# A change to a kernel

A Trainium2 kernel in Tile for eight cores. Each change is traced through the code before it is run; then its result is given, and at the end why.

## The inputs

From the reference program:

~~~python
D_MODEL = 1024
BATCH = 1
SEQ = 1024
DEPTH = 1
CHUNK = 64
N_META = 16
D_MIX = D_MODEL
D_LRU = D_MIX // 2
D_ATT = D_MIX - D_LRU
N_ATT_HEADS = 4
ATT_VDIM = D_ATT // N_ATT_HEADS
ATT_QKDIM = ATT_VDIM // 2
D_QK = N_ATT_HEADS * 2 * ATT_QKDIM
ROT_DIM = ATT_QKDIM // 4
ROPE_THETA = 500000.0
N_LRU_BLOCKS = 8
LRU_BLOCK = D_LRU // N_LRU_BLOCKS
CONV_W = 4
LRU_C = 8.0
Q_BLOCK = 128
EPS = 1e-6
SUBLN_EPS = 1e-5
D_IN = 2 * D_QK + D_ATT + D_ATT + D_LRU + D_LRU
kernel_name = "hybrid_diffattn_rglru_meta_chunk_causal"
_first_inputs = setup_float32
_narrow_inputs = setup_float32
~~~

The reference program's inputs, by name, type and shape, before any split over the cores:

~~~text
x: bfloat16 [1, 1024, 1024]
meta_tokens: bfloat16 [16, 1024]
norm_w: bfloat16 [1, 1024]
w_in: bfloat16 [1, 1024, 3072]
conv_w: bfloat16 [1, 4, 512]
conv_b: bfloat16 [1, 512]
w_rgate: bfloat16 [1, 8, 64, 64]
b_rgate: bfloat16 [1, 512]
w_igate: bfloat16 [1, 8, 64, 64]
b_igate: bfloat16 [1, 512]
lru_L: bfloat16 [1, 512]
lambda_q1: bfloat16 [1, 64]
lambda_k1: bfloat16 [1, 64]
lambda_q2: bfloat16 [1, 64]
lambda_k2: bfloat16 [1, 64]
subln_w: bfloat16 [1, 128]
w_out: bfloat16 [1, 1024, 1024]
final_norm_w: bfloat16 [1024]
~~~

## The kernel

This version passes the check below. Lines that stand in the diff are not repeated here, as marked.

~~~python
import numpy as np
import concourse.bass as bass
import concourse.tile as tile
from concourse import mybir
from concourse.libnrt import PhysicalAddress, get_dma_mask_from_physical, logical_to_physical_core_id
AF = mybir.ActivationFunctionType
OP = mybir.AluOpType
AX = mybir.AxisListType
BF = mybir.dt.bfloat16
F32 = mybir.dt.float32
EIGHT = ("core_a", "core_b", "hbm")
LAM_INIT = 0.2
EPS = 1e-6
SUBLN_EPS = 1e-5
T = 1040
H = 528
BIG = -1.0e30
def input_shard_spec():
    return {
        "x": (None, EIGHT, None),
        "conv_w": (None, None, EIGHT),
        "conv_b": (None, EIGHT),
        "w_rgate": (None, EIGHT, None, None),
        "b_rgate": (None, EIGHT),
        "w_igate": (None, EIGHT, None, None),
        "b_igate": (None, EIGHT),
        "lru_L": (None, EIGHT),
    }
def _bf16(a):
# ... lines 30 to 44 stand in the diff
    ang = pos[:, None] * inv[None, :].astype(np.float32)
    cos, sin = np.cos(ang).T, np.sin(ang).T
    return np.stack([np.concatenate([cos, cos]), np.concatenate([sin, sin])], axis=1)
def kernel(tc, ins, outs):
    nc = tc.nc
    groups = [list(range(8))]
    pid = nc.partition_id()
# ... lines 52 to 57 stand in the diff
    w_in, w_out = ins["w_in"], ins["w_out"]
    PE, ACT, DVE = mybir.EngineType.PE, mybir.EngineType.Activation, mybir.EngineType.DVE
    with tc.sbuf_pool(name="sb", bufs=1) as sb, \
         tc.psum_pool(name="ps", bufs=1) as ps, \
         nc.allow_non_contiguous_dma(reason="small vectors"):
        order = tc.manual_schedule(engines={PE, ACT, DVE})
        order.__enter__()
        def S(shape, dt, name, bufs=None):
            if bufs is None:
                return sb.tile(shape, dt, name=name)
            return sb.tile(shape, dt, name=name, tag=name, bufs=bufs)
        def big(shape=(128, 1024), dt=F32):
# ... lines 70 to 158 stand in the diff
        nc.gpsimd.tensor_copy(out=fw[0:1, 0:1], in_=wg[0:1, 0, 0:1])
        wol = w_out[0, 512:1024, :].rearrange("(r s c) f -> r c s f", r=8, s=4)
        for r in range(8):
            nc.sync.dma_start(out=wo[16 * r:16 * r + 16, 4:8, :], in_=wol[r])
        nc.sync.dma_start(out=wo[:, 0:4, :], in_=w_out[0, 0:512, :].rearrange("(h p) f -> p h f", p=128))
        nc.sync.dma_start(out=fw[:], in_=ins["final_norm_w"][:].rearrange("(o f) -> o f", o=1).to_broadcast([128, 1024]))
        sm0 = S([16, 2], F32, "sm0")
        nc.scalar.activation(out=junk[0:16, :], in_=xm[:], func=AF.Square, accum_out=sm0[:, 0:1])
# ... lines 167 to 173 stand in the diff
        umT = S([128, 8, 16], BF, "umT")
        nc.vector.tensor_copy(out=umT[:], in_=tpm[:])
        psr = gen([128, 8])
        nc.tensor.matmul(psr[:], sr[:].rearrange("p a c -> p (a c)"), cc[0:8, 0:8], start=True, stop=True)
        svf = S([128, 8], F32, "svf")
        nc.vector.tensor_copy(out=svf[:], in_=psr[:])
        dg = S([64, 4, 64], BF, "dg")
        for j in range(4):
            nc.gpsimd.tensor_scalar(out=dg[:, j, :], in0=cc[0:64, 0:64], scalar1=svf[0:64, j:j + 1], scalar2=None, op0=OP.mult)
        hb = S([128, 2], F32, "hb")
        nc.vector.tensor_scalar(out=hb[:], in0=svf[:, 5:7], scalar1=0.5, scalar2=None, op0=OP.mult)
        L = svf[:, 7:8]
        spt = S([128, 8], F32, "spt")
        nc.vector.tensor_scalar(out=spt[:, 5:6], in0=L, scalar1=-1.0, scalar2=None, op0=OP.mult)
        nc.vector.tensor_tensor(out=spt[:, 0:1], in0=L, in1=spt[:, 5:6], op=OP.min)
        nc.scalar.activation(out=spt[:, 1:2], in_=spt[:, 0:1], func=AF.Exp)
        nc.vector.tensor_scalar(out=spt[:, 2:3], in0=spt[:, 1:2], scalar1=1.0, scalar2=None, op0=OP.add)
        nc.scalar.activation(out=spt[:, 3:4], in_=spt[:, 2:3], func=AF.Ln)
        nc.vector.tensor_scalar(out=spt[:, 4:5], in0=spt[:, 2:3], scalar1=-1.0, scalar2=None, op0=OP.add)
        nc.vector.tensor_tensor(out=spt[:, 4:5], in0=spt[:, 1:2], in1=spt[:, 4:5], op=OP.subtract)
        nc.vector.tensor_tensor(out=spt[:, 3:4], in0=spt[:, 3:4], in1=spt[:, 4:5], op=OP.add)
        nc.vector.tensor_scalar(out=spt[:, 5:6], in0=L, scalar1=-1.0, scalar2=0.0, op0=OP.mult, op1=OP.max)
        nc.vector.tensor_tensor(out=spt[:, 3:4], in0=spt[:, 3:4], in1=spt[:, 5:6], op=OP.add)
# ... lines 197 to 205 stand in the diff
            nc.vector.tensor_tensor(out=lt[:], in0=lq[:, 2 * i, :], in1=lq[:, 2 * i + 1, :], op=OP.mult)
            nc.vector.tensor_reduce(out=ls[:, i:i + 1], in_=lt[:], axis=AX.X, op=OP.add)
        nc.scalar.activation(out=ls[:, 0:2], in_=ls[:, 0:2], func=AF.Exp)
        nc.vector.tensor_scalar(out=ls[:, 2:3], in0=ls[:, 1:2], scalar1=ls[:, 0:1], scalar2=-LAM_INIT, op0=OP.subtract, op1=OP.add)
# ... lines 210 to 261 stand in the diff
        kc = S([128, T], BF, "kc")
        ks = S([128, T], BF, "ks")
        prm = gen([128, 16])
        nc.tensor.matmul(prm[:], perm, kq0[:, 0:16], start=True, stop=True)
        nc.vector.tensor_tensor(out=ks[:, 0:16], in0=prm[:], in1=rt[:, 1, 0:16], op=OP.mult)
        def rope(hf):
# ... lines 268 to 280 stand in the diff
            pc = gen([128, W])
# ... lines 282 to 294 stand in the diff
        def st_gate_mm():
# ... lines 296 to 309 stand in the diff
        nc.gpsimd.memset(kmT[:], 0.0)
        nc.gpsimd.tensor_copy(out=kmT[:, 0:16], in_=kT[:, 0:16])
        oo = S([128, 8, 128], BF, "oo")
        probs = {}
        def meta_max(hf):
            smm = gen([128, 4, 16])
            for i in range(4):
                q0 = 512 * hf + 128 * i
                nc.tensor.matmul(smm[:, i, :], qT[:, q0:q0 + 128], kT[:, 0:16], start=True, stop=True)
            nc.vector.tensor_reduce(out=mxm[:, 4 * hf:4 * hf + 4], in_=smm[:], axis=AX.X, op=OP.max, negate=True)
        def st_scores(i):
            qs = slice(128 * i, 128 * i + 128)
            nk = 128 * (i + 1)
# ... lines 323 to 331 stand in the diff
        def st_row(i):
            pr = gen([128, 128])
            nc.tensor.matmul(pr[:], nmz[:, i, :], ident, start=True, stop=True)
            nc.scalar.activation(out=qT[64:65, 128 * i:128 * i + 128], in_=pr[64:65, :], func=AF.Copy)
        def st_probs(i):
            qs = slice(128 * i, 128 * i + 128)
# ... lines 338 to 345 stand in the diff
            else:
                pe = gen([128, 128])
                nc.tensor.matmul(pe[:], kmT[:], qT[:, qs], start=True, stop=True)
                nc.scalar.activation(out=P[:, 0:8, :], in_=p[:], func=AF.Exp, scale=SC)
                nc.scalar.activation(out=P[:, 8, :], in_=pe[:], func=AF.Exp, scale=SC)
            probs[i] = P
        def st_av(i):
            P = probs[i]
            o = gen([128, 132])
            for j in range(i + 1):
                nc.tensor.matmul(o[:, 0:129], P[:, j, :], va[:, j, 0:129], start=(j == 0), stop=False)
            nc.tensor.matmul(o[:, 0:129], P[:, i + 1, :], vm[:, 0:129], start=False, stop=True)
            rc = S([128, 1], F32, "rc", 2)
            nc.vector.reciprocal(out=rc[:], in_=o[:, 128:129])
            nc.vector.tensor_scalar(out=oo[:, i, :], in0=o[:, 0:128], scalar1=rc[:], scalar2=fac[:], op0=OP.mult, op1=OP.mult)
        th = S([128, H], F32, "th")
        aa = S([128, H], F32, "aa")
        tr = []
        def st_gates():
            for g in range(2):
                t_ = S([128, H], F32, f"tri{g}")
                for c in range(2):
                    pg = gen([128, W])
                    for b in (0, 64):
                        nc.tensor.matmul(pg[b:b + 64, :], wri[b:b + 64, 64 * g:64 * g + 64], xc[b:b + 64, c, :], start=True, stop=True)
                    nc.scalar.activation(out=t_[:, W * c:W * c + W], in_=pg[:], func=AF.Tanh, scale=0.5, bias=hb[:, g:g + 1])
                tr.append(t_)
        ix = S([128, H], F32, "ix")
        a2 = S([128, H], F32, "a2")
        m2 = S([128, H], F32, "m2")
        mu = S([128, H], F32, "mu")
        bb = S([128, H], F32, "bb")
        def st_th():
            nc.scalar.activation(out=th[:], in_=tr[0][:], func=AF.Tanh, scale=sp4[:, 0:1], bias=sp4[:, 0:1])
            nc.scalar.activation(out=aa[:], in_=tr[0][:], func=AF.Exp, scale=sp4[:, 1:2], bias=sp4[:, 1:2])
            nc.gpsimd.tensor_tensor(out=a2[:], in0=aa[:], in1=aa[:], op=OP.mult)
            nc.gpsimd.tensor_scalar(out=a2[:], in0=a2[:], scalar1=1.0, scalar2=None, op0=OP.add)
            nc.gpsimd.tensor_tensor(out=m2[:], in0=a2[:], in1=th[:], op=OP.mult)
            nc.gpsimd.memset(m2[0:64, 0:1], 1.0)
            nc.gpsimd.tensor_scalar(out=ix[:], in0=tr[1][:], scalar1=1.0, scalar2=0.25, op0=OP.add, op1=OP.mult)
            nc.gpsimd.tensor_tensor(out=ix[:], in0=ix[:], in1=xc[:].rearrange("p c w -> p (c w)"), op=OP.mult)
        def st_mu():
            nc.scalar.preload_act_table_set("natural_log_exp_and_others")
            nc.scalar.activation(out=mu[:], in_=m2[:], func=AF.Ln, bias=eps_t[:, 2:3])
            nc.scalar.activation(out=mu[:], in_=mu[:], func=AF.Exp, scale=0.5)
            nc.gpsimd.tensor_tensor(out=bb[:], in0=mu[:], in1=ix[:], op=OP.mult)
        hh = S([128, H], F32, "hh")
        h0 = S([128, 1], F32, "h0")
        yg = S([64, 1024], BF, "yg")
        def st_scan(b):
            if b == 0:
                nc.vector.tensor_tensor_scan(out=hh[0:64, :], data0=aa[0:64, :], data1=bb[0:64, :], initial=0.0, op0=OP.mult, op1=OP.add)
                nc.vector.tensor_copy(out=h0[64:128, :], in_=hh[0:64, H - 1:H])
            else:
# ... lines 400 to 406 stand in the diff
        st_scores(0)
        st_scores(1)
        st_row(0)
        st_scores(2)
        st_scores(3)
        meta_max(1)
        st_row(1)
        st_probs(0)
        st_row(2)
        st_probs(1)
        st_scores(4)
        st_row(3)
        st_probs(2)
        st_scores(5)
        st_vm()
        st_sg2(0)
        st_sg2(1)
        st_row(4)
        st_probs(3)
        st_av(0)
        st_scores(6)
        st_row(5)
        st_av(1)
        st_mu()
# ... lines 431 to 438 stand in the diff
        st_row(7)
        st_scan(0)
        st_av(4)
        st_probs(6)
        st_scan(1)
        st_av(5)
        st_probs(7)
        st_av(6)
        st_av(7)
        st_gate_mm()
        st_gate_act()
        ra = S([128, 8, 128], BF, "ra")
        rl = S([128, 4, 128], BF, "rl")
        with tc.collective(replica_groups=groups, shared_outs=[ra[:], rl[:]], sems=2) as cl:
            inc1 = cl.remote_dma_broadcast_einops(rl[:], yg[:], remote_sem=cl.sems[1], rearrange="R (s c) (S t) -> S (R c) s t", sizes={"s": 4, "t": 128})
            inc0 = cl.remote_dma_broadcast_einops(ra[:], oo[:], remote_sem=cl.sems[0], rearrange="R p S c -> S p R c")
            cl.wait_inc(cl.sems[1], inc1, acquire=[rl[:]])
            cl.wait_inc(cl.sems[0], inc0, acquire=[ra[:]])
        order.__exit__(None, None, None)
        parts = ((0, 512), (512, 768), (768, 1024))
        po = [gen([128, c1 - c0]) for c0, c1 in parts]
        for n, (c0, c1) in enumerate(parts):
            nc.tensor.matmul(po[n][:], ident, x_nat[:, c0:c1], start=True, stop=False)
            for i in range(4):
                nc.tensor.matmul(po[n][:], rl[:, i, :], wo[:, 4 + i, c0:c1], start=False, stop=False)
        dd = S([128, 4, 128], F32, "dd")
# ... lines 465 to 470 stand in the diff
            else:
                nc.vector.tensor_tensor_reduce(out=junk2[:, 0:128], in0=dd[:, h, :], in1=dd[:, h, :], scale=1.0, scalar=0.0,
                                               op0=OP.mult, op1=OP.add, accum_out=fs[:, h:h + 1])
        nc.vector.tensor_tensor(out=dd[:], in0=dd[:], in1=G[:], op=OP.mult)
        nc.scalar.activation(out=fs[:, 4:8], in_=fs[:, 0:4], func=AF.Ln, scale=1.0 / 128, bias=eps_t[:, 1:2])
        nc.scalar.activation(out=fs[:, 4:8], in_=fs[:, 4:8], func=AF.Exp, scale=-0.5)
        on = S([128, 4, 128], BF, "on")
        aT = S([128, 4, 128], BF, "aT")
        pa = big((128, 4, 128), BF)
        for h2 in range(2):
            for h in (2 * h2, 2 * h2 + 1):
                if h % 2 == 0:
                    nc.vector.tensor_scalar(out=on[:, h, :], in0=dd[:, h, :], scalar1=fs[:, 4 + h:5 + h], scalar2=None, op0=OP.mult)
                else:
                    nc.scalar.activation(out=on[:, h, :], in_=dd[:, h, :], func=AF.Copy, scale=fs[:, 4 + h:5 + h])
                nc.tensor.transpose(pa[:, h, :], on[:, h, :], ident)
            if h2 == 0:
                nc.vector.tensor_copy(out=aT[:, 0:2, :], in_=pa[:, 0:2, :])
            else:
                nc.scalar.activation(out=aT[:, 2:4, :], in_=pa[:, 2:4, :], func=AF.Copy)
        ex = S([128, 1024], F32, "ex")
        for n, (c0, c1) in enumerate(parts):
            for h in range(4):
                nc.tensor.matmul(po[n][:], aT[:, h, :], wo[:, h, c0:c1], start=False, stop=(h == 3))
            nc.scalar.activation(out=junk[:, c0:c1], in_=po[n][:], func=AF.Square, accum_out=fs[:, 8 + n:9 + n])
            if n == 2:
                nc.vector.tensor_reduce(out=fs[:, 11:12], in_=fs[:, 8:11], axis=AX.X, op=OP.add)
            nc.vector.tensor_tensor(out=ex[:, c0:c1], in0=po[n][:], in1=fw[:, c0:c1], op=OP.mult)
        nc.scalar.activation(out=fs[:, 11:12], in_=fs[:, 11:12], func=AF.Ln, scale=1.0 / 1024, bias=eps_t[:, 0:1])
        nc.scalar.activation(out=fs[:, 11:12], in_=fs[:, 11:12], func=AF.Exp, scale=-0.5)
        NF = 4
        FW = 1024 // NF
        fin = [S([128, FW], BF, f"fin{i}") for i in range(NF)]
        allo = [S([128, 8, FW], BF, f"allo{i}") for i in range(NF)]
        for i in range(NF):
            cs = slice(FW * i, FW * i + FW)
            nc.vector.tensor_scalar(out=fin[i][:], in0=ex[:, cs], scalar1=fs[:, 11:12], scalar2=None, op0=OP.mult)
        ov = out[0, :, :].rearrange("(r p) f -> p r f", p=128)
        with tc.collective(replica_groups=groups, shared_outs=[a[:] for a in allo], sems=NF) as cl:
            for arm in tc.SwitchCoreId([mybir.EngineType.Pool, mybir.EngineType.SP], n=256):
                rank = arm.logical % 8
                phys = [logical_to_physical_core_id(arm.logical - rank + r, arm.node_id_4) for r in range(8)]
                to = PhysicalAddress.from_phys(phys[0], node_id=arm.node_id_4)
                masks = [get_dma_mask_from_physical(p, phys[0]) for p in phys]
                arrivals = sum(m.bit_count() for m in masks)
                for i in range(NF):
                    cl.remote_dma(allo[i][:, rank, :], fin[i][:], remote_sem=cl.sems[i], pid=to.pnc, routing_id=to.rid, dma_engine_mask=masks[rank])
                if rank == 0:
                    for i in range(NF):
                        cl.wait_inc(cl.sems[i], arrivals, acquire=[allo[i][:]])
                        nc.sync.dma_start(out=ov[:, :, FW * i:FW * i + FW], in_=allo[i][:])
~~~

## The check

Each version is built for the chip and then run in the instruction-level simulator with its race detector on. The run must end, and the outputs must be finite and agree with the reference within bounds. A version can fail by a data race, a semaphore race, a deadlock, NaN or inf, wrong values, a read of memory that it has not written, or a refusal by the build. The simulator fills memory that was never written with NaN and refuses most reads of bytes that still belong to an earlier tile. Tile gives a tile its slot at its first write; tiles of one tag take their slots in the order in which the code first writes them, while other ready work may be reordered; a deadlock over slots is found when the kernel is built.

## Change 1, to the kernel above

~~~diff
--- before.py
+++ after.py
@@ -30,15 +30,20 @@
     import ml_dtypes
     return np.ascontiguousarray(np.asarray(a, np.float32).astype(ml_dtypes.bfloat16))
 def _consts():
-    c = np.zeros((128, 512), np.float32)
+    c = np.zeros((128, 256), np.float32)
     c[:, 0:128] = np.eye(128)
     for b in (0, 64):
         for i in range(8):
             c[b + i + 8, 128 + b + i] = -1.0
             c[b + i, 128 + b + i + 8] = 1.0
-    c[0, 256:256 + 64] = 1.0
-    c[0, 384 + 64:512] = BIG
     return c
+def _mask_rows():
+    m = np.zeros((32, T + 1024), np.float32)
+    m[0, 0:T] = 1.0
+    for j in range(8):
+        m[1 + j, 16 + 128 * j + 64:16 + 128 * j + 128] = BIG
+        m[1 + j, T + 128 * j:T + 128 * j + 64] = 1.0
+    return m
 def _rope_rows():
     pos = np.arange(T, dtype=np.float32)
     inv = np.power(np.float32(500000.0), -np.arange(0, 16, 2, dtype=np.float32) / np.float32(16))
@@ -52,6 +57,7 @@
     head = pid // 2
     par = pid % 2
     cst = nc.inline_tensor(_bf16(_consts()), name="cst_tab")
+    mask_d = nc.inline_tensor(_bf16(_mask_rows()), name="mask_tab")
     rope_d = nc.inline_tensor(_bf16(_rope_rows()), name="rope_tab")
     fac_d = nc.inline_tensor(np.array([[1.0, 0.0], [0.0, 1.0]], np.float32), name="fac_tab")
     x, out = ins["x"], outs[0]
@@ -70,89 +76,119 @@
             return ps.tile(list(shape), dt, name="big", tag="big", bufs=2)
         def gen(shape, dt=F32):
             return ps.tile(list(shape), dt, name="gen", tag="gen", bufs=4)
+        x_nat = S([128, 1024], BF, "x_nat")
+        nc.sync.dma_start(out=x_nat[:, 0:256], in_=x[0, :, 0:256])
+        cc = S([128, 256], BF, "cc")
+        nc.scalar.dma_start(out=cc[:, 0:128], in_=cst[:, 0:128])
+        nw8 = S([8, 128], BF, "nw8")
+        nc.scalar.dma_start(out=nw8[:], in_=ins["norm_w"][0, :].rearrange("(k p) -> k p", p=128))
         nc.scalar.preload_act_table_set("natural_log_exp_and_others")
-        x_nat = S([128, 1024], BF, "x_nat")
-        nc.sync.dma_start(out=x_nat[:], in_=x[0, :, :])
-        nwb = S([128, 1024], BF, "nwb")
-        nc.scalar.dma_start(out=nwb[:], in_=ins["norm_w"][0:1, :].to_broadcast([128, 1024]))
-        cc = S([128, 512], BF, "cc")
-        nc.scalar.dma_start(out=cc[:], in_=cst[:, :])
+        nc.sync.dma_start(out=x_nat[:, 256:1024], in_=x[0, :, 256:1024])
         ident, perm = cc[:, 0:128], cc[:, 128:256]
-        qind, kbig = cc[:, 256:384], cc[:, 384:512]
         w3 = w_in[0, :, :].rearrange("(k p) c -> p k c", p=128)
+        w6 = w_in[0, :, :].rearrange("(k p) (b c) -> p k b c", p=128, c=512)
         wl = S([128, 8, 128], BF, "wl")
-        nc.sync.dma_start(out=wl[:, :, 0:64], in_=w3[:, :, bass.ds(pid * 64 + 2048, 64)])
-        nc.sync.dma_start(out=wl[:, :, 64:128], in_=w3[:, :, bass.ds(pid * 64 + 2560, 64)])
         wkq = S([128, 8, 128], BF, "wkq")
-        nc.sync.dma_start(out=wkq[:, :, 0:64], in_=w3[:, :, bass.ds(pid * 64 + 512, 64)])
-        nc.sync.dma_start(out=wkq[:, :, 64:128], in_=w3[:, :, bass.ds(pid * 64, 64)])
+        for ks_ in (slice(0, 4), slice(4, 8)):
+            nc.sync.dma_start(out=wl[:, ks_, 0:64], in_=w3[:, ks_, bass.ds(pid * 64 + 2048, 64)])
+            nc.sync.dma_start(out=wl[:, ks_, 64:128], in_=w3[:, ks_, bass.ds(pid * 64 + 2560, 64)])
+            nc.sync.dma_start(out=wkq[:, ks_, 0:64], in_=w3[:, ks_, bass.ds(pid * 64 + 512, 64)])
+            nc.sync.dma_start(out=wkq[:, ks_, 64:128], in_=w3[:, ks_, bass.ds(pid * 64, 64)])
         xm = S([16, 1024], BF, "xm")
-        nc.gpsimd.dma_start(out=xm[:], in_=ins["meta_tokens"][:, :])
+        nwb = S([16, 1024], BF, "nwb")
         sr = S([8, 2, 64], BF, "sr")
-        nc.gpsimd.dma_start(out=sr[0:4, :, :], in_=ins["conv_w"][0, :, :].unsqueeze(1).to_broadcast([4, 2, 64]))
-        for i, n in enumerate(("conv_b", "b_rgate", "b_igate", "lru_L")):
-            nc.gpsimd.dma_start(out=sr[4 + i:5 + i, :, :], in_=ins[n][0:1, :].unsqueeze(1).to_broadcast([1, 2, 64]))
         wri = S([128, 128], BF, "wri")
-        for b in (0, 64):
-            nc.sync.dma_start(out=wri[b:b + 64, 0:64], in_=ins["w_rgate"][0, 0, :, :])
-            nc.sync.dma_start(out=wri[b:b + 64, 64:128], in_=ins["w_igate"][0, 0, :, :])
         rt = S([128, 2, T], BF, "rt")
         kT = S([128, T], BF, "kT")
         qT = S([128, 1024], BF, "qT")
         lq = S([128, 4, 64], BF, "lq")
-        for i, n in enumerate(("lambda_q1", "lambda_k1", "lambda_q2", "lambda_k2")):
-            nc.sync.dma_start(out=lq[:, i, :], in_=ins[n][0:1, :].to_broadcast([128, 64]))
         fab = S([128, 2], F32, "fab")
-        nc.sync.dma_start(out=fab[:], in_=fac_d[bass.ds(par, 1), :].to_broadcast([128, 2]))
         sw = S([128, 128], BF, "sw")
-        nc.sync.dma_start(out=sw[:], in_=ins["subln_w"][0:1, :].to_broadcast([128, 128]))
+        nc.vector.memset(rt[:, 0, :], 1.0)
+        nc.vector.memset(rt[:, 1, :], 0.0)
         eps_t = S([128, 3], F32, "eps_t")
         nc.vector.memset(eps_t[:, 0:1], EPS)
         nc.vector.memset(eps_t[:, 1:2], SUBLN_EPS)
         nc.vector.memset(eps_t[:, 2:3], 1e-36)
         nmz = S([128, 8, 128], BF, "nmz")
-        nc.gpsimd.memset(nmz[:], 0.0)
         junk = S([128, 1024], BF, "junk")
         junk2 = S([128, 512], BF, "junk2")
+        pieces = ((0, 1), (1, 1), (2, 2), (4, 2), (6, 2))
+        where = {k0 + j: (n, j) for n, (k0, kn) in enumerate(pieces) for j in range(kn)}
+        uT = [S([128, kn, 128], BF, f"uT{i}") for i, (k0, kn) in enumerate(pieces)]
+        ev = [S([128, 8, kn, 128], BF, f"ev{i}") for i, (k0, kn) in enumerate(pieces)]
+        pn = gen([128, 8], BF)
+        nc.tensor.transpose(pn[:], nw8[:], cc[0:8, 0:8])
+        nwT = S([128, 8], F32, "nwT")
+        nc.vector.tensor_copy(out=nwT[:], in_=pn[:])
+        for i, (k0, kn) in enumerate(pieces):
+            tp = gen([128, 2, 128], BF)
+            for j in range(kn):
+                k = k0 + j
+                nc.tensor.transpose(tp[:, j, :], x_nat[:, 128 * k:128 * k + 128], ident)
+                if k % 2 == 0:
+                    nc.vector.tensor_scalar(out=uT[i][:, j, :], in0=tp[:, j, :], scalar1=nwT[:, k:k + 1], scalar2=None, op0=OP.mult)
+                else:
+                    nc.scalar.activation(out=uT[i][:, j, :], in_=tp[:, j, :], func=AF.Copy, scale=nwT[:, k:k + 1])
         st = S([128, 4], F32, "st")
         nc.scalar.activation(out=junk[:, 0:512], in_=x_nat[:, 0:512], func=AF.Square, accum_out=st[:, 0:1])
-        nc.vector.tensor_tensor_reduce(out=junk2[:], in0=x_nat[:, 512:1024], in1=x_nat[:, 512:1024], scale=1.0 , scalar=1024.0 * EPS,
+        nc.vector.tensor_tensor_reduce(out=junk2[:], in0=x_nat[:, 512:1024], in1=x_nat[:, 512:1024], scale=1.0, scalar=1024.0 * EPS,
                                        op0=OP.mult, op1=OP.add, accum_out=st[:, 1:2])
         nc.vector.tensor_tensor(out=st[:, 2:3], in0=st[:, 0:1], in1=st[:, 1:2], op=OP.add)
         nc.scalar.activation(out=st[:, 3:4], in_=st[:, 2:3], func=AF.Ln, scale=1.0 / 1024)
         nc.scalar.activation(out=st[:, 3:4], in_=st[:, 3:4], func=AF.Exp, scale=-0.5)
         rs = st[:, 3:4]
-        u = S([128, 1024], BF, "u")
-        NP = 4
-        uT = [S([128, 2, 128], BF, f"uT{i}") for i in range(NP)]
-        ev = [S([128, 8, 2, 128], BF, f"ev{i}") for i in range(NP)]
-        for i in range(NP):
-            c = slice(256 * i, 256 * i + 256)
-            nc.vector.scalar_tensor_tensor(out=u[:, c], in0=x_nat[:, c], scalar=rs, in1=nwb[:, c], op0=OP.mult, op1=OP.mult)
-            tp = gen([128, 2, 128], BF)
-            for k in range(2):
-                nc.tensor.transpose(tp[:, k, :], u[:, 256 * i + 128 * k:256 * i + 128 * k + 128], ident)
-            nc.scalar.activation(out=uT[i][:], in_=tp[:], func=AF.Copy)
-        nc.vector.memset(rt[:, 0, :], 1.0)
-        nc.vector.memset(rt[:, 1, :], 0.0)
+        rh = S([128, 2], BF, "rh")
+        nc.vector.tensor_copy(out=rh[:, 0:1], in_=rs)
+        nc.vector.tensor_tensor(out=rh[:, 1:2], in0=rs, in1=rh[:, 0:1], op=OP.subtract)
+        ptr = gen([2, 128], BF)
+        nc.tensor.transpose(ptr[:], rh[:], ident)
+        rr = S([2, 128], BF, "rr")
+        nc.vector.tensor_copy(out=rr[:], in_=ptr[:])
+        ra_rs = S([2, 8, 128], BF, "ra_rs")
+        on2 = S([2, 128], BF, "on2")
+        nc.vector.memset(on2[:], 1.0)
+        wu = big()
+        for j in range(10):
+            nc.tensor.matmul(wu[:, 0:512], x_nat[:, 0:128], x_nat[:, 0:512], start=True, stop=True)
+        NP = len(pieces)
+        with tc.collective(replica_groups=groups, shared_outs=[e[:] for e in ev] + [ra_rs[:]], sems=NP + 1) as cl:
+            for i in range(NP):
+                inc = cl.remote_dma_broadcast_einops(ev[i][:], uT[i][:], remote_sem=cl.sems[i], repeat="R p k t -> S p R k t")
+                if i == NP - 2:
+                    incr = cl.remote_dma_broadcast_einops(ra_rs[:], rr[:], remote_sem=cl.sems[NP], repeat="R p t -> S p R t")
+            for i in range(NP):
+                cl.wait_inc(cl.sems[i], inc, acquire=[ev[i][:]])
+            cl.wait_inc(cl.sems[NP], incr, acquire=[ra_rs[:]])
+        nc.scalar.dma_start(out=cc[:, 128:256], in_=cst[:, 128:256])
+        nc.gpsimd.dma_start(out=xm[:], in_=ins["meta_tokens"][:, :])
+        nc.gpsimd.dma_start(out=nwb[:], in_=ins["norm_w"][0:1, :].to_broadcast([16, 1024]))
+        nc.gpsimd.dma_start(out=sr[0:4, :, :], in_=ins["conv_w"][0, :, :].unsqueeze(1).to_broadcast([4, 2, 64]))
+        for i, n in enumerate(("conv_b", "b_rgate", "b_igate", "lru_L")):
+            nc.gpsimd.dma_start(out=sr[4 + i:5 + i, :, :], in_=ins[n][0:1, :].unsqueeze(1).to_broadcast([1, 2, 64]))
         nc.sync.dma_start(out=rt[0:16, :, :], in_=rope_d[:, :, :])
         nc.sync.dma_start(out=rt[64:80, :, :], in_=rope_d[:, :, :])
-        wu = big()
-        for j in range(8):
-            nc.tensor.matmul(wu[:, 0:512], uT[3][:, j % 2, :], x_nat[:, 0:512], start=True, stop=True)
-        with tc.collective(replica_groups=groups, shared_outs=[e[:] for e in ev], sems=NP) as cl:
-            for i in range(NP):
-                inc = cl.remote_dma_broadcast_einops(ev[i][:], uT[i][:], remote_sem=cl.sems[i], repeat="R p k t -> S p R k t")
-            for i in range(NP):
-                cl.wait_inc(cl.sems[i], inc, acquire=[ev[i][:]])
+        nc.sync.dma_start(out=kT[64:96, :], in_=mask_d[:, 0:T])
+        nc.sync.dma_start(out=qT[64:96, :], in_=mask_d[:, T:T + 1024])
+        for b in (0, 64):
+            nc.sync.dma_start(out=wri[b:b + 64, 0:64], in_=ins["w_rgate"][0, 0, :, :])
+            nc.sync.dma_start(out=wri[b:b + 64, 64:128], in_=ins["w_igate"][0, 0, :, :])
+        nc.vector.memset(kT[96:128, :], 0.0)
+        nc.vector.memset(qT[96:128, :], 0.0)
+        nc.gpsimd.memset(nmz[:], 0.0)
         wg = S([128, 8, 512], BF, "wg")
-        wv = S([128, 8, 128], BF, "wv")
+        wv = S([128, 8, 512], BF, "wv")
+        wvh = S([128, 8, 128], BF, "wvh")
         wo = S([128, 8, 1024], BF, "wo")
         fw = S([128, 1024], BF, "fw")
         first = uT[NP - 1][0:1, 0, 0:1]
-        nc.vector.tensor_copy(out=wg[0:1, 0, 0:1], in_=first)
         nc.vector.tensor_copy(out=wv[0:1, 0, 0:1], in_=first)
-        nc.sync.dma_start(out=wv[:], in_=w3[:, :, bass.ds(head * 128 + 1024, 128)])
+        nc.sync.dma_start(out=wv[:], in_=w3[:, :, 1024:1536])
+        for i, n in enumerate(("lambda_q1", "lambda_k1", "lambda_q2", "lambda_k2")):
+            nc.sync.dma_start(out=lq[:, i, :], in_=ins[n][0:1, :].to_broadcast([128, 64]))
+        nc.sync.dma_start(out=fab[:], in_=fac_d[bass.ds(par, 1), :].to_broadcast([128, 2]))
+        nc.sync.dma_start(out=sw[:], in_=ins["subln_w"][0:1, :].to_broadcast([128, 128]))
+        nc.sync.dma_start(out=wvh[:], in_=w3[:, :, bass.ds(head * 128 + 1024, 128)])
         nc.sync.dma_start(out=wg[:], in_=w3[:, :, 1536:2048])
         nc.gpsimd.tensor_copy(out=wo[0:1, 0, 0:1], in_=wg[0:1, 0, 0:1])
         nc.gpsimd.tensor_copy(out=wo[0:1, 4, 0:1], in_=wg[0:1, 0, 0:1])
@@ -167,7 +203,7 @@
         nc.scalar.activation(out=sm0[:, 1:2], in_=sm0[:, 0:1], func=AF.Ln, scale=1.0 / 1024, bias=eps_t[0:16, 0:1])
         nc.scalar.activation(out=sm0[:, 1:2], in_=sm0[:, 1:2], func=AF.Exp, scale=-0.5)
         um = S([16, 1024], BF, "um")
-        nc.vector.scalar_tensor_tensor(out=um[:], in0=xm[:], scalar=sm0[:, 1:2], in1=nwb[0:16, :], op0=OP.mult, op1=OP.mult)
+        nc.vector.scalar_tensor_tensor(out=um[:], in0=xm[:], scalar=sm0[:, 1:2], in1=nwb[:], op0=OP.mult, op1=OP.mult)
         tpm = gen([128, 8, 16], BF)
         for k in range(8):
             nc.tensor.transpose(tpm[:, k, :], um[:, 128 * k:128 * k + 128], cc[0:16, 0:16])
@@ -197,9 +233,6 @@
         sp4 = S([128, 2], F32, "sp4")
         nc.vector.tensor_scalar(out=sp4[:, 0:1], in0=spt[:, 3:4], scalar1=4.0, scalar2=None, op0=OP.mult)
         nc.vector.tensor_scalar(out=sp4[:, 1:2], in0=spt[:, 3:4], scalar1=-4.0, scalar2=None, op0=OP.mult)
-        nc.vector.memset(kT[64:128, :], 0.0)
-        nc.vector.memset(kT[64:65, :], 1.0)
-        nc.vector.memset(qT[64:128, :], 0.0)
         lt = S([128, 64], F32, "lt")
         ls = S([128, 4], F32, "ls")
         for i in range(2):
@@ -210,52 +243,59 @@
         fac = S([128, 1], F32, "fac")
         nc.vector.scalar_tensor_tensor(out=fac[:], in0=ls[:, 2:3], scalar=fab[:, 1:2], in1=fab[:, 0:1], op0=OP.mult, op1=OP.add)
         swf = S([128, 128], F32, "swf")
-        nc.gpsimd.tensor_scalar(out=swf[:], in0=sw[:], scalar1=0.5 * (1.0 - LAM_INIT), scalar2=None, op0=OP.mult)
+        nc.gpsimd.tensor_scalar(out=swf[:], in0=sw[:], scalar1=0.5 * (1.0 - LAM_INIT), scalar2=rs, op0=OP.mult, op1=OP.mult)
+        rs5 = S([128, 1], F32, "rs5")
+        nc.gpsimd.tensor_scalar(out=rs5[:], in0=rs, scalar1=0.5, scalar2=None, op0=OP.mult)
         nc.scalar.preload_act_table_set("exp_and_others")
+        rx = [gen([128, 512]) for hf in range(2)]
+        for hf in range(2):
+            nc.tensor.matmul(rx[hf][:], on2[:], ra_rs[:, 4 * hf:4 * hf + 4, :], start=True, stop=True)
+        rc_ = S([128, 2, T], F32, "rc_")
+        nc.vector.tensor_copy(out=rc_[:, :, 0:16], in_=rt[:, :, 0:16])
+        for hf in range(2):
+            for j in range(2):
+                nc.vector.tensor_tensor(out=rc_[:, j, 16 + 512 * hf:528 + 512 * hf], in0=rx[hf][:], in1=rt[:, j, 16 + 512 * hf:528 + 512 * hf], op=OP.mult)
         pl = big()
         pk = big()
         for k in range(8):
-            e, kk = ev[k // 2], k % 2
+            n, j = where[k]
             for w, p in ((wl, pl), (wkq, pk)):
                 for hf in range(2):
-                    nc.tensor.matmul(p[:, 512 * hf:512 * hf + 512], w[:, k, :], e[:, 4 * hf:4 * hf + 4, kk, :], start=(k == 0), stop=(k == 7))
+                    nc.tensor.matmul(p[:, 512 * hf:512 * hf + 512], w[:, k, :], ev[n][:, 4 * hf:4 * hf + 4, j, :], start=(k == 0), stop=(k == 7))
         def proj_m(w):
             pt = gen([128, 16])
             for k in range(8):
                 nc.tensor.matmul(pt[:], w[:, k, :], umT[:, k, :], start=(k == 0), stop=(k == 7))
             return pt
-        lxb = S([64, 3 + T], BF, "lxb")
+        lxb = S([128, 3 + T], BF, "lxb")
         nc.gpsimd.memset(lxb[:, 0:3], 0.0)
         pm = proj_m(wl)
-        nc.vector.tensor_copy(out=lxb[:, 3:19], in_=pm[0:64, :])
+        nc.vector.tensor_copy(out=lxb[0:64, 3:19], in_=pm[0:64, :])
         kq0 = S([128, T], BF, "kq0")
         pm = proj_m(wkq)
         nc.vector.tensor_copy(out=kq0[:, 0:16], in_=pm[:])
-        nc.scalar.activation(out=lxb[:, 19:19 + 1024], in_=pl[0:64, :], func=AF.Copy)
-        nc.vector.tensor_copy(out=kq0[:, 16:528], in_=pk[:, 0:512])
+        nc.scalar.activation(out=kq0[:, 16:528], in_=pk[:, 0:512], func=AF.Copy)
+        for hf in range(2):
+            nc.vector.tensor_tensor(out=lxb[:, 19 + 512 * hf:531 + 512 * hf], in0=pl[:, 512 * hf:512 * hf + 512], in1=rx[hf][:], op=OP.mult)
         nc.scalar.activation(out=kq0[:, 528:1040], in_=pk[:, 512:1024], func=AF.Copy)
         va = S([128, 8, 130], BF, "va")
-        nc.gpsimd.memset(va[:, :, 128:129], 1.0)
+        vo = S([128, 4, 2, 130], BF, "vo")
+        nc.gpsimd.memset(vo[:, :, :, 128:130], 1.0)
         vm = S([128, 130], BF, "vm")
         nc.gpsimd.memset(vm[:], 0.0)
         nc.gpsimd.memset(vm[0:16, 128:129], 1.0)
-        vps = {}
-        def st_v(r2):
-            hf = r2 // 2
-            if r2 % 2 == 0:
-                vps[hf] = gen([128, 4, 128])
-            pv = vps[hf]
-            for r in (2 * (r2 % 2), 2 * (r2 % 2) + 1):
-                for k in range(8):
-                    nc.tensor.matmul(pv[:, r, :], ev[k // 2][:, 4 * hf + r, k % 2, :], wv[:, k, :], start=(k == 0), stop=(k == 7))
-            if r2 % 2 == 1:
-                nc.vector.tensor_copy(out=va[:, 4 * hf:4 * hf + 4, 0:128], in_=pv[:])
+        def st_v():
+            pv = gen([128, 4, 128])
+            for k in range(8):
+                n, j = where[k]
+                nc.tensor.matmul(pv[:].rearrange("p a b -> p (a b)"), uT[n][:, j, :], wv[:, k, :], start=(k == 0), stop=(k == 7))
+            nc.scalar.activation(out=vo[:, :, 0, 0:128], in_=pv[:], func=AF.Copy, scale=rs)
+            nc.vector.tensor_scalar(out=vo[:, :, 1, 0:128], in0=pv[:], scalar1=rs, scalar2=None, op0=OP.mult)
         def st_vm():
             pm = gen([16, 128])
             for k in range(8):
-                nc.tensor.matmul(pm[:], umT[:, k, :], wv[:, k, :], start=(k == 0), stop=(k == 7))
+                nc.tensor.matmul(pm[:], umT[:, k, :], wvh[:, k, :], start=(k == 0), stop=(k == 7))
             nc.vector.tensor_copy(out=vm[0:16, 0:128], in_=pm[:])
-        st_v(0)
         order.__exit__(None, None, None)
         order = tc.manual_schedule(engines={ACT})
         order.__enter__()
@@ -268,13 +308,17 @@
             lo, hi, xlo = 528 * hf, 528 + 512 * hf, 16 + 512 * hf
             prp = gen([128, 512])
             nc.tensor.matmul(prp[:], perm, kq0[:, xlo:hi], start=True, stop=True)
-            nc.vector.tensor_tensor(out=kc[:, lo:hi], in0=kq0[:, lo:hi], in1=rt[:, 0, lo:hi], op=OP.mult)
-            nc.vector.tensor_tensor(out=ks[:, xlo:hi], in0=prp[:], in1=rt[:, 1, xlo:hi], op=OP.mult)
+            nc.vector.tensor_tensor(out=kc[:, lo:hi], in0=kq0[:, lo:hi], in1=rc_[:, 0, lo:hi], op=OP.mult)
+            nc.vector.tensor_tensor(out=ks[:, xlo:hi], in0=prp[:], in1=rc_[:, 1, xlo:hi], op=OP.mult)
             nc.vector.tensor_tensor(out=kT[0:64, lo:hi], in0=kc[0:64, lo:hi], in1=ks[0:64, lo:hi], op=OP.add)
             nc.vector.tensor_tensor(out=qT[0:64, 512 * hf:512 * hf + 512], in0=kc[64:128, xlo:hi], in1=ks[64:128, xlo:hi], op=OP.add)
         rope(0)
+        st_v()
+        with tc.collective(replica_groups=groups, shared_outs=[va[:]], sems=1) as cl:
+            inc = cl.remote_dma_broadcast_einops(va[:], vo[:].rearrange("p a b c -> p (a b) c"), remote_sem=cl.sems[0], rearrange="R p S c -> S p R c")
+            cl.wait_inc(cl.sems[0], inc, acquire=[va[:]])
         sgl = S([128, 1024], BF, "sgl")
-        nc.scalar.activation(out=sgl[64:128, :], in_=pl[64:128, :], func=AF.Tanh, scale=0.5)
+        nc.scalar.activation(out=sgl[64:128, :], in_=lxb[64:128, 19:19 + 1024], func=AF.Tanh, scale=0.5)
         W = H // 2
         xc = S([128, 2, W], BF, "xc")
         for c in range(2):
@@ -282,13 +326,13 @@
             for b in range(2):
                 o = 512 * b + W * c
                 for j in range(4):
-                    nc.tensor.matmul(pc[64 * b:64 * b + 64, :], dg[:, j, :], lxb[:, o + j:o + j + W], start=(j == 0), stop=(j == 3))
+                    nc.tensor.matmul(pc[64 * b:64 * b + 64, :], dg[:, j, :], lxb[0:64, o + j:o + j + W], start=(j == 0), stop=(j == 3))
             nc.scalar.activation(out=xc[:, c, :], in_=pc[:], func=AF.Identity, bias=svf[:, 4:5])
         rope(1)
         sg2 = S([128, 512], F32, "sg2")
         def st_sg2(b):
             cs = slice(512 * b, 512 * b + 512)
-            nc.vector.scalar_tensor_tensor(out=sg2[64 * b:64 * b + 64, :], in0=sgl[64:128, cs], scalar=1.0, in1=pl[64:128, cs], op0=OP.add, op1=OP.mult)
+            nc.vector.scalar_tensor_tensor(out=sg2[64 * b:64 * b + 64, :], in0=sgl[64:128, cs], scalar=1.0, in1=lxb[64:128, 19 + 512 * b:531 + 512 * b], op0=OP.add, op1=OP.mult)
         tg = S([128, 512], F32, "tg")
         G = S([128, 4, 128], F32, "G")
         gate_psum = []
@@ -296,14 +340,13 @@
             pgt = gen([128, 512])
             gate_psum.append(pgt)
             for k in range(8):
-                nc.tensor.matmul(pgt[:], uT[k // 2][:, k % 2, :], wg[:, k, :], start=(k == 0), stop=(k == 7))
+                n, j = where[k]
+                nc.tensor.matmul(pgt[:], uT[n][:, j, :], wg[:, k, :], start=(k == 0), stop=(k == 7))
         def st_gate_act():
             pgt = gate_psum[0]
             nc.scalar.preload_act_table_set("exp_and_others")
-            nc.scalar.activation(out=tg[:], in_=pgt[:], func=AF.Tanh, scale=0.5)
+            nc.scalar.activation(out=tg[:], in_=pgt[:], func=AF.Tanh, scale=rs5[:])
             nc.scalar.preload_act_table_set("natural_log_exp_and_others")
-            nc.vector.scalar_tensor_tensor(out=G[:].rearrange("p a b -> p (a b)"), in0=tg[:], scalar=1.0, in1=pgt[:], op0=OP.add, op1=OP.mult)
-            nc.gpsimd.tensor_tensor(out=G[:], in0=G[:], in1=swf[:].unsqueeze(1).to_broadcast([128, 4, 128]), op=OP.mult)
         SC = 0.125
         mxm = S([128, 8], F32, "mxm")
         kmT = S([128, 128], BF, "kmT")
@@ -323,9 +366,7 @@
             p = gen([128, 512]) if i < 4 else big()
             for a in range(0, nk, 512):
                 b = min(a + 512, nk)
-                nc.tensor.matmul(p[:, a:b], qT[:, qs], kT[:, 16 + a:16 + b], start=True, stop=b < nk)
-                if b == nk:
-                    nc.tensor.matmul(p[:, nk - 128:nk], qind, kbig, start=False, stop=True)
+                nc.tensor.matmul(p[:, a:b], qT[:, qs], kT[:, 16 + a:16 + b], start=True, stop=True)
             mx = S([128, 1], F32, "mx", 3)
             nc.vector.tensor_reduce(out=mx[:], in_=p[:, 0:nk], axis=AX.X, op=OP.max, negate=True)
             nc.vector.tensor_tensor(out=nmz[:, i, 64:65], in0=mx[:], in1=mxm[:, i:i + 1], op=OP.min)
@@ -338,8 +379,7 @@
             P = S([128, 9, 128], BF, "P", 3)
             p = gen([128, 4, 128]) if i < 3 else big((128, 8, 128))
             for j in range(i + 1):
-                nc.tensor.matmul(p[:, j, :], kT[:, 16 + 128 * j:144 + 128 * j], qT[:, qs], start=True, stop=j < i)
-            nc.tensor.matmul(p[:, i, :], kbig, qind, start=False, stop=True)
+                nc.tensor.matmul(p[:, j, :], kT[:, 16 + 128 * j:144 + 128 * j], qT[:, qs], start=True, stop=True)
             if i < 7:
                 nc.tensor.matmul(p[:, i + 1, :], kmT[:], qT[:, qs], start=True, stop=True)
                 nc.scalar.activation(out=P[:, 0:i + 2, :], in_=p[:, 0:i + 2, :], func=AF.Exp, scale=SC)
@@ -400,7 +440,6 @@
                 nc.vector.tensor_tensor_scan(out=hh[64:128, 16:H], data0=aa[64:128, 16:H], data1=bb[64:128, 16:H], initial=h0[64:128, :], op0=OP.mult, op1=OP.add)
             bs = slice(64 * b, 64 * b + 64)
             nc.gpsimd.tensor_tensor(out=yg[:, 512 * b:512 * b + 512], in0=hh[bs, 16:H], in1=sg2[bs, :], op=OP.mult)
-        st_v(1)
         st_gates()
         st_th()
         meta_max(0)
@@ -431,8 +470,6 @@
         st_scores(7)
         st_probs(4)
         st_av(2)
-        st_v(2)
-        st_v(3)
         st_row(6)
         st_av(3)
         st_probs(5)
@@ -465,6 +502,8 @@
         fs = S([128, 12], F32, "fs")
         for h2 in range(2):
             nc.vector.tensor_tensor(out=dd[:, 2 * h2:2 * h2 + 2, :], in0=ra[:, 4 * h2:4 * h2 + 4:2, :], in1=ra[:, 4 * h2 + 1:4 * h2 + 4:2, :], op=OP.add)
+        nc.vector.scalar_tensor_tensor(out=G[:].rearrange("p a b -> p (a b)"), in0=tg[:], scalar=1.0, in1=gate_psum[0][:], op0=OP.add, op1=OP.mult)
+        nc.gpsimd.tensor_tensor(out=G[:], in0=G[:], in1=swf[:].unsqueeze(1).to_broadcast([128, 4, 128]), op=OP.mult)
         for h in range(4):
             if h < 2:
                 nc.scalar.activation(out=junk[:, 0:128], in_=dd[:, h, :], func=AF.Square, accum_out=fs[:, h:h + 1])
~~~

### Trace

1. The hunks in order.
   - `_consts` shrinks to 256 columns, `_mask_rows` is added and `mask_d` is inlined.
   - The prologue changes: `x_nat` is loaded in two parts, there are new `nw8`, `nwT` and five `pieces`, and `uT` no longer carries the norm factor `rs`.
   - `rh`, `ptr`, `rr` and `ra_rs` carry `rs` to all cores on a sixth semaphore.
   - `kT[64:96]` and `qT[64:96]` come by DMA. `wv` grows to 512 columns and `wvh` is new.
   - `um` reads `nwb[:]`, and the old `kT`/`qT` memsets go.
   - `swf` and `rs5` take `rs`. `rx` (two `gen` tiles) and `rc_` are new.
   - `lxb` has 128 partitions and is written from `pl` and `rx`.
   - `vo` and a collective into `va` are new, and `st_v` is rewritten.
   - `rope`, `sgl`, the conv and `st_sg2` read `rc_` and `lxb`.
   - The gate product moves after the late collective. The mask matmuls and the old `st_v` calls go.

2. Mask rows. Partition 64+r of both tiles receives mask row r. `kT` row 64 is 1.0 over 1040 columns, and row 65+j is BIG at keys 16+128j+64 to 16+128j+127. `qT` row 64 is 0 and row 65+j is 1.0 at queries 128j to 128j+63. For j=0, queries 0–63 against keys 80–143 get BIG. For j=7, queries 896–959 against columns 976–1039 get it. A query of block i has only row 65+i set, so other blocks receive 0. Partitions 96–127 are memset in both tiles. The columns of `kmT` copied from `kT[:, 0:16]` have row 64 at 1 and no BIG. The single matmul with `start=True, stop=True` therefore replaces the removed pair.

3. Is `qT` row 64 still zero when the maxima are taken? `st_scores(i)` and `meta_max` read it before `st_row(i)` writes those queries. `meta_max(1)` follows `st_row(0)`, but its queries start at 512. This closes.

4. Prologue. `pn` is [128,8] from `nw8` and `cc[0:8, 0:8]`, with an even unit-step 2-byte output. Each `tp` is written and read only for j below `kn`. `where` maps k=0 to (0,0), k=3 to (2,1) and k=7 to (4,1). `rh` holds `rs` as a high and a low bf16 part, `ptr` turns it into two rows, and `on2` of ones sums them, so `rx[hf]` holds `rs` of each token on all partitions.

5. First collective: six semaphores for five `ev` tiles and `ra_rs`. `incr` is kept apart, while `inc` from the last piece serves all five waits although `kn` is 1 or 2. Could the count depend on `kn`? The helper's body is not printed, so this stays unproven. In the final collective the arrivals come from engine masks, not from shapes.

6. The `v` path. `st_v` gives local tokens times all four heads, scaled by `rs`. `vo` index (a b) is 2·head+par, the destination rank, since `head = pid // 2`. `va[:, R, :]` receives the tokens of rank R, and columns 128–129 come from the memset of `vo`. All of `va` is thus written by the exchange that `acquire=[va[:]]` covers.

7. Norm factors elsewhere. `rc_` columns 0–15 copy `rt` and the rest are `rt` times `rs`, so `rope` scales k and q. The gate uses `rs5` inside tanh, and `swf` carries `rs` for the linear factor. The algebra agrees. `lxb[64:128, 3:19]` is never written, but `sgl` and `st_sg2` start at column 19 and the conv reads partitions 0–63. `st_sg2` has both SBUF inputs starting at partition 64.

8. PSUM slots. `gen` has four. `rx[0]` and `rx[1]` stay live until `lxb` is formed, and the two `proj_m` tiles take the other two, which makes four. In the tail, the gate tile stays live and `po` takes three, four again. `pa` is `big`, and the new G product releases the gate tile without needing another `gen`. There is no slot cycle. Two `big` at two banks each plus four `gen` make eight banks.

9. Operands of each new DVE instruction. `rc_` takes `rx[hf]` (PSUM) with `rt` (SBUF), which is legal. `vo` takes `pv` with the pointer scalar `rs`, which is legal. The G product takes `tg` (SBUF) and `gate_psum[0]` (PSUM), which is legal.

10. Next is `nc.vector.tensor_tensor(out=lxb[:, 19 + 512 * hf:531 + 512 * hf], in0=pl[:, 512 * hf:512 * hf + 512], in1=rx[hf][:], op=OP.mult)`. `pl = big()` comes from `ps`, and `rx = [gen([128, 512]) for hf in range(2)]` comes from `ps` too. Is either a pointer scalar or a copy in SBUF? Neither is: both are [128,512] fp32 tensor inputs in PSUM, and no line moves `rx` to SBUF under that name. The Trainium skill's page "PSUM — Partial Sum Buffer" allows a VectorE instruction at most one tensor input from PSUM and says that a second reads as zeros on the chip, without an error. The exceptions it names do not include `tensor_tensor`.

11. The consequence if the instruction reaches execution with that behaviour: `lxb` columns 19 to 1042 become 0. Then `st_sg2` gives (tanh(0)+1)·0 = 0 and `yg` is 0, so the LRU half of the mix vanishes with finite numbers. If the builder enforces the operand rule, the kernel stops there instead. The old code evacuated `pl` by a one-input ACT copy, and `st_sg2` paired it with `sgl` in SBUF, so neither met the rule.

12. Remaining places. SBUF growth is about 6 KiB for `wv`, 2 KiB for `wvh`, 8 KiB for `rc_` and 2 KiB for `vo`, less the removed `u`; with the large tiles listed it stays well under the limit. The writes of `vo` by ACT and DVE go to different b.

13. Weighing. The certain fault is the `lxb` product with two PSUM tensor inputs; it is met on every schedule and in both trips, hf 0 and 1. The shared `inc` is only possible. An operand rule of the engine is visible from the memory spaces when the instruction is built, so a refusal is the likelier first failure. Zeros in `lxb`, hence wrong values, come second, and a pass would need the rule to be neither checked nor modelled.

Verdict before the run: the build refuses it (chance of passing: 17 in 100).

### Result

The version was refused by the build.

~~~text
AssertionError: tensor_tensor: in0 and in1 cannot both be in PSUM; an instruction reads at most one non-scalar input from PSUM (copy one to SBUF first)
~~~

## Trying a fix

Step 10 found it: in the message's `tensor_tensor`, in0 is `pl` from `big()` and in1 is `rx[hf]` from `gen`, both PSUM. The repair needs one factor in SBUF; copying `rx` keeps the product in fp32 until `lxb`.

~~~diff
--- before.py
+++ after.py
@@ -251,4 +251,7 @@
         for hf in range(2):
             nc.tensor.matmul(rx[hf][:], on2[:], ra_rs[:, 4 * hf:4 * hf + 4, :], start=True, stop=True)
+        rxs = S([128, 1024], F32, "rxs")
+        for hf in range(2):
+            nc.scalar.activation(out=rxs[:, 512 * hf:512 * hf + 512], in_=rx[hf][:], func=AF.Copy)
         rc_ = S([128, 2, T], F32, "rc_")
         nc.vector.tensor_copy(out=rc_[:, :, 0:16], in_=rt[:, :, 0:16])
@@ -277,5 +280,5 @@
         nc.scalar.activation(out=kq0[:, 16:528], in_=pk[:, 0:512], func=AF.Copy)
         for hf in range(2):
-            nc.vector.tensor_tensor(out=lxb[:, 19 + 512 * hf:531 + 512 * hf], in0=pl[:, 512 * hf:512 * hf + 512], in1=rx[hf][:], op=OP.mult)
+            nc.vector.tensor_tensor(out=lxb[:, 19 + 512 * hf:531 + 512 * hf], in0=pl[:, 512 * hf:512 * hf + 512], in1=rxs[:, 512 * hf:512 * hf + 512], op=OP.mult)
         nc.scalar.activation(out=kq0[:, 528:1040], in_=pk[:, 512:1024], func=AF.Copy)
         va = S([128, 8, 130], BF, "va")
~~~

The product now takes `pl` from PSUM and `rxs` from SBUF, and the other printed two-input DVE instructions have at most one PSUM input. `rxs` adds 4 KiB per partition, for about 180 KiB in all, and lets both `rx` slots go earlier. The copies follow their matmuls, so they close no cycle. The main risk is a fault that the refusal hid, in the new exchanges or in the extra bf16 rounding of the gate input. Chance of passing: 72 in 100.

The patched version passed the check.

The run confirms that one PSUM factor in the `lxb` product is enough for the build, and that nothing behind the refusal fails the check; the patched version was not run on a chip. The fault is cured, with no part of the change given up. The cost is 4 KiB per partition and two ACT copies. The `rc_` products stay legal with `rx[hf]` beside `rt`, and no other printed place needs mending.

## Why change 1 failed

A VectorE instruction may take at most one tensor input from PSUM, a rule that the builder enforces and that agrees with the Trainium skill's page "PSUM — Partial Sum Buffer". Before the change, a one-input ACT copy evacuated `pl[0:64, :]`, and `st_sg2` paired `pl[64:128, cs]` with `sgl` in SBUF, so these lines never had two PSUM inputs.

On a chip. The build refuses this version, so no program exists and nothing reaches a chip.

The trace in hindsight. The forecast before the first run was right. Step 10 decided it, by tracing `pl` and `rx` to the same pool and applying the one-PSUM-input rule, and step 13 chose the refusal as first; its open question, whether the builder checks the rule, is settled by the message. Step 5's doubt about the shared `inc` rested on a helper body that is not printed. In a pushed broadcast each sender adds 2 to every receiver's semaphore, 16 in all, which makes the count independent of `kn`, and the patched version passed with it. Step 12's list of SBUF growth leaves out the 2 KiB of `ra_rs`, which does not alter its conclusion.

To carry over. For each VectorE instruction with two tensor inputs that a change adds, or whose inputs it moves, trace each tensor input to its pool and confirm that at most one is in PSUM; a pointer scalar does not count.
